# Decoder step with gated linear attention and a product-key expert lookup

A Trainium2 kernel in raw Bass, and a series of changes to it. Each change is traced through the code, then its result is given.

The kernel first builds one list, `PLAN`, of numbered events, and the sync, scalar, vector and tensor engines each walk it in order, acting on the events that concern them. Projection jobs rotate through three PSUM banks of `PJ`; `pj_done` tells the scalar or vector engine that a bank is full, and `pj_act` or `pj_dve` tells the tensor engine that it is free again. A "choice" normalises a query, scores it against two key sets and picks 16 expert rows; GpSimd then gathers those rows into rings of `UB` = 6 and `VB` = 8 buffers. For each of 32 passes the vector engine forms 16 dot products with the u rows, the scalar engine applies gelu, and the tensor engine sums the weighted v rows in groups of four. Semaphore counts, many of them derived from places in `PLAN`, order the work across engines.

## The inputs

The reference program's inputs, by name, type and shape:

~~~text
x_prompt: float32 [1, 512, 1024]
x_sample: float32 [8, 1, 1024]
state_gla: float32 [1, 8, 4, 128, 256]
p_prompt: float32 [1, 1, 512, 256]
p_sample: float32 [1, 8, 1, 256]
w_in: float32 [1, 1024, 7184]
w_s: float32 [1, 8, 128, 128]
b_s: float32 [1, 8, 128]
ln_v_g: float32 [1, 1024]
ln_v_b: float32 [1, 1024]
w_gk: float32 [1, 16, 512]
b_gk: float32 [1, 512]
gla_norm_g: float32 [1, 256]
w_br_a: float32 [1, 1024, 1024]
w_br_b: float32 [1, 1024, 1024]
w_o: float32 [1, 1024, 1024]
ln1_g: float32 [1, 1024]
ln1_b: float32 [1, 1024]
peer_wq: float32 [1, 1024, 2048]
peer_keys: float32 [1, 8, 2, 128, 128]
peer_u: float32 [1, 16384, 1024]
peer_v: float32 [1, 16384, 1024]
ln2_g: float32 [1, 1024]
ln2_b: float32 [1, 1024]
w_pe: float32 [1, 256, 1024]
w_pg: float32 [1, 1024, 1024]
~~~

## The kernel

This version passes the check below. Parts that the changes do not touch are left out, as marked.

~~~python
import math
from contextlib import ExitStack
import concourse.bass as bass
from concourse import mybir
F32 = mybir.dt.float32
U32 = mybir.dt.uint32
ALU = mybir.AluOpType
ACT = mybir.ActivationFunctionType
AX = mybir.AxisListType
D = 1024
T, S = 512, 8
N = T + S
NT = T // 128
KC = D // 128
G = 8
H, DK, DV, RANK = 4, 128, 256, 16
PH, NK, TOPK = 8, 128, 16
SLOTS = PH * TOPK
EPS = 1e-5
ALPHA = 2.0 ** 0.25
TAU = 16.0
NEG = -3.0e38
BC = 256
BLOCKS = [f"{name}{i}" for name, width in (("q", H * DK), ("k", H * DK), ("v", D), ("va", D), ("ua", D), ("r", D),
                                           ("ga", D), ("gb", D), ("bra", D), ("brb", D)) for i in range(width // BC)]
TILES = ((0, 1), (2, 3, NT))
NG = (256, 256 + S)
CW = 256 + S
RING = 3
ROUTE_PARTS = 7
AHEAD = 4
UB, VB = 6, 8
LAG = 4
PAIR = 2 * TOPK
ITERS = NT * PH
SAMPLE_ROUTES_AT = 21
SAMPLE_DOTS_AT, SAMPLE_SUMS_AT = 26, 28
REST_AT = {0: 18, 1: 20, 2: 27, NT: 30}
def group(j):
    return 0 if j < 2 else 1
def rows(j):
    return 128 if j < NT else S
def cols(j):
    return slice(128 * j, 128 * j + rows(j))
def local(j):
    return slice(128 * (j % 2), 128 * (j % 2) + 128) if j < NT else slice(256, CW)
def columns(g, name):
    return [("job", g, name, i, c) for i in range(2 if name in ("q", "k") else 4) for c in range(2)]
def natural(g, name, i):
    return [("job", g, name, i, j) for j in TILES[g]]
def weave(a, b):
    out, done = [], 0
    for i, e in enumerate(a):
        out.append(e)
        upto = (i + 1) * len(b) // len(a)
        out += b[done:upto]
        done = upto
    return out
def mixers(g):
# ... lines 60 to 83 left out
    ua = columns(g, "ua")
    vln = [("vln", j, part) for j in TILES[g] for part in range(2)]
    out += weave(ua, vln)
    out += weave(columns(g, "ga"), [("job", g, "z", half, j) for j in TILES[g] for half in range(2)])
    out += columns(g, "bra")
    return out
def out_rows(g):
    return [("job", g, "wo", i, j) for i in range(4) for j in TILES[g]]
def queries(g):
    return [("job", g, "wq", i, j) for i in range(PH) for j in TILES[g]]
def cost(e):
    if e[0] == "job":
        return {"low": 1.5, "decay": 1.0, "wo": 3.8, "wq": 3.8, "att": 1.2, "o": 1.6, "kv": 1.0, "ot": 1.0, "z": 2.0,
                "outer": 1.4, "os": 3.2, "sk": 1.0, "t1": 1.0, "t2": 1.0}.get(e[2], 3.6)
    return 1.0
def spread_over(events, first, last):
    table, total, run = {}, sum(cost(e) for e in events), 0.0
    start = first[0] * TOPK + first[1]
    n = last[0] * TOPK + last[1] - start + 1
    for e in events:
        at = start + min(int(run / total * n), n - 1)
        table.setdefault(divmod(at, TOPK), []).append(e)
        run += cost(e)
    return table
def turn(g, name, j):
    return [("job", g, name, half, j) for half in range(2)]
def rest(j):
    return turn(1, "t2", j) + [("job", 1, w, s, j) for s in range(4) for w in ("pg", "pe")]
def choice(j, h):
    parts = [("route", j, h, part) for part in range(ROUTE_PARTS)]
    return parts[:2] + [("q turn", j, h), ("scores", j, h)] + parts[2:]
def choices_at():
    table = {}
    def put(events, step, slots):
        for e, k in zip(events, slots):
            table.setdefault(divmod(TOPK * step + k, TOPK), []).append(e)
    for r in range(1, ITERS):
        if r == 1:
            put(choice(0, 1), -1, (1, 2, 2, 3, 4, 5, 6, 7, 8))
        elif r == 2:
            put(choice(0, 2), -1, (9, 10, 11, 12, 13, 14, 16, 18, 20))
        elif r - 3 in range(SAMPLE_ROUTES_AT - 1, SAMPLE_ROUTES_AT + 2):
            put(choice(*divmod(r, PH)), r - 3, (8, 9, 10, 11, 12, 13, 14, 15, 15))
        elif r == 2 * PH:
            put(choice(*divmod(r, PH)), r - 3, (7, 9, 10, 11, 13, 15, 16, 18, 20))
        else:
            put(choice(*divmod(r, PH)), r - 3, (2, 4, 8, 9, 12, 14, 16, 18, 20))
    for half in range(2):
        put(choice(NT, half), SAMPLE_ROUTES_AT + half, (0, 1, 2, 3, 4, 5, 6, 7, 7))
    put([("samples",)], SAMPLE_ROUTES_AT + 1, (7,))
    return table
def plan():
    x1 = [[("x1", j, part) for part in range(2)] for j in range(NT + 1)]
    wo, wq = out_rows(0), queries(0)
    out = mixers(0) + wo[:7] + x1[0][:1] + wo[7:] + x1[0][1:] + turn(0, "t1", 0) + wq[:1]
    out += choice(0, 0)
    out += x1[1] + turn(0, "t1", 1) + wq[1:2]
    second = out_rows(1) + [e for j in TILES[1] for e in x1[j]]
    second += [e for j in TILES[1] for e in turn(1, "t1", j)]
    wq2 = queries(1)
    behind = spread_over(wq[2:] + mixers(1) + second + wq2[:1], (-1, 0), (13, 6))
    behind.update(spread_over(wq2[1:], (13, 10), (15, 15)))
    for j, at in REST_AT.items():
        for k, e in enumerate(rest(j)):
            behind.setdefault((at, k + 2), []).append(e)
            if e[2] == "pe":
                behind.setdefault((at, k + 4), []).append(("take", e))
    choices = choices_at()
    for n in range(-1, ITERS + 2):
        for k in range(TOPK if n <= ITERS else LAG):
            if n == SAMPLE_DOTS_AT and k % 2 == 0:
                out.append(("sample dot", k // 2))
            if n == SAMPLE_SUMS_AT and k == 0:
                out.append(("sample weights",))
            if n == SAMPLE_SUMS_AT and k in (6, 7, 14, 15):
                out.append(("job", 1, "ssum", k % 2, k // 8))
            if n == SAMPLE_SUMS_AT + 1 and k in (5, 7):
                out.append(("x2", NT, k // 2 - 2))
            if n + 1 < ITERS:
                out.append(("dots", n + 1, k))
            if PH < n < ITERS and n % PH == 1 and k in (5, 7):
                out.append(("x2", n // PH - 1, k // 2 - 2))
            if n in range(ITERS) and k == 1:
                out.append(("gelu", n))
            if n in range(ITERS) and k == 3:
                out.append(("weights", n))
                if n % 2:
                    out.append(("spread", n // 2))
            d = TOPK * (n - 1) + k - 3 - LAG
            if d % 4 == 0 and d in range(ITERS * TOPK):
                out.append(("sums", *divmod(d, TOPK)))
            b = (TOPK * (n - SAMPLE_DOTS_AT) + k + 1) // 2
            if k % 2 and b in range(S):
                out += [("job", 1, "row", b, s) for s in range(2)]
            out += choices.get((n, k), [])
            out += behind.get((n, k), [])
    out += [("x2", NT - 1, part) for part in range(2)]
    out += [x for e in rest(NT - 1) for x in ((e, ("take", e)) if e[2] == "pe" else (e,))]
    return out
PLAN = plan()
JOB = {e: n for n, e in enumerate(e for e in PLAN if e[0] == "job")}
ON_DVE = ("kv", "ot", "outer", "brb", "z", "bra", "wo", "pe", "row", "ssum")
ACT_DONE = {e: n + 1 for n, e in enumerate(e for e in JOB if e[2] not in ON_DVE)}
DVE_DONE = {e: n + 1 for n, e in enumerate(e for e in JOB if e[2] in ON_DVE)}
JOB_AT = list(JOB)
BANKS = 3
FIRST = 32 - S
def stream_of(g):
    order = [(name, 2 if name in ("q", "k") else 4) for name in ("q", "k", "v", "r", "gb", "brb", "va", "ua", "ga", "bra")]
    out = [(g, name, i) for name, n in order for i in ((2, 3, 0, 1) if name == "gb" else range(n))]
    out += [(g, "wo", i, half) for i in range(2) for half in range(2)]
    return out + [(g, "wq", i, half) for i in range(PH // 2) for half in range(2)]
STREAM = stream_of(0) + stream_of(1)
AT = {b: s for s, b in enumerate(STREAM)}
def last_job(b):
    return max(n for e, n in JOB.items() if e[1:3] == b[:2] and e[3] // (2 if b[1] in ("wo", "wq") else 1) == b[2])
def numbers(keys):
    return {k: n for n, k in enumerate(keys)}
ROUTE = numbers(e[1:3] for e in PLAN if e[0] == "route" and e[3] == 0)
LN = numbers(e[:2] for e in PLAN if e[0] in ("vln", "x1", "x2") and e[2] == 0)
X2 = numbers(e[1] for e in PLAN if e[0] == "x2" and e[2] == 0)
REST = numbers(e[4] for e in PLAN if e[0] == "job" and e[2:4] == ("pe", 3))
PT_IN = {j: sum(16 if i == NT else 128 for i in list(REST)[:REST[j] + 1]) for j in REST}
U_SAMPLE, V_SAMPLE = (SAMPLE_DOTS_AT + 1) * TOPK, (SAMPLE_SUMS_AT - 1) * TOPK
def u_number(n, k):
    before = k // 2 + 1 if n == SAMPLE_DOTS_AT + 1 else S if n > SAMPLE_DOTS_AT else 0
    return n * TOPK + k + before
def u_sample(b):
    return U_SAMPLE + 3 * b
def v_number(n, k):
    before = 4 * (1 + k // 8) if n == SAMPLE_SUMS_AT - 1 else S if n >= SAMPLE_SUMS_AT else 0
    return n * TOPK + k + before
def v_sample(b):
    return V_SAMPLE + b % 4 + 12 * (b // 4)
def tokens_of(k):
    return 8 * (k % 4) + k // 4
def decoder_step(nc, x_all, x_t, state, p_t, w_blk, w_gkl, w_gk, b_gk, ws_t, ws0, b_s, lnv_g, lnv_b, gn_g,
                 w_o, ln1_g, ln1_b, w_q, keys_t, u_tab, v_tab, ln2_g, ln2_b, w_pe, w_pg,
                 y_all, st_p, st_s, cv_p, cv_s):
    with ExitStack() as ctx:
        def sem(name):
            return ctx.enter_context(nc.semaphore(name))
        def tensor(name, shape, dt=F32):
            return ctx.enter_context(nc.sbuf_tensor(name, shape, dt))
        WORDS = 51944
# ... lines 229 to 231 left out
        placed = []
        def at(off, *shape, dtype=F32):
            n = math.prod(shape)
            assert off + n <= WORDS, (off, n)
            placed.append(off)
            t = nc.alloc_sbuf_tensor_at(f"at{off}_{len(placed)}", [128, *shape], dtype, offset=base + 4 * off)
            return t[(slice(None),) * (1 + len(shape))]
        place = [0]
        def room(n):
            place[0] += n
            return place[0] - n
        def take(*shape):
            return at(room(math.prod(shape)), *shape)
        TW = KC * CW
        O_RING = room(RING * 2048)
        ring = [at(O_RING + 2048 * i, KC, BC) for i in range(RING)]
        ring_wide = [at(O_RING + 2048 * i, KC // 2, 512) for i in range(RING)]
        keysT = take(2 * PH, NK)
        O_X1 = room((NT + 1) * D)
        x1 = at(O_X1, NT + 1, D)
        O_LNA = room(2 * D)
        lna_g, lna_b = at(O_LNA, D), at(O_LNA + D, D)
        qS = at(O_LNA, 2, 256)
        ln2g, ln2b = take(D), take(D)
        wsT = take(G, 128)
        Sst = take(H, DV)
        gkl, wgk = take(CW)[0:RANK], take(H * DK)[0:RANK]
        gl = take(KC, RANK)
        bsrow = take(G * 128)[0:1]
        ubuf = [take(D) for _ in range(UB)]
        vbuf = [take(D) for _ in range(VB)]
        wpadV = [take(PAIR, 32) for _ in range(2)]
        Q = [take(PH, 256) for _ in range(2)]
        onehot = take(2, TOPK, TOPK)
        scores = onehot.rearrange("p a b c -> p (a b c)")[:, 0:2 * NK].rearrange("p (a b) -> p a b", a=2)
        cand = onehot.rearrange("p a b c -> p (a b c)")[:, 2 * NK:2 * NK + TOPK * TOPK]
        qT = take(2, 128)
        O_X, O_QK, O_R = room(TW), room(TW), room(TW)
        xT, qkT, rT = (at(o, KC, CW) for o in (O_X, O_QK, O_R))
        gbT, x1T, uaT = qkT, qkT, rT
        O_L = room(2592)
        logT, gaT = at(O_L, H, CW), at(O_L, KC, CW)
        Ep, Em = at(O_L + H * CW, H, 128), at(O_L + H * CW + 512, H, 128)
        o_at = O_L + H * CW
        oN = [at(o_at, H, DV), at(O_X1 + 2 * D, H, DV)]
        attS, knat = at(o_at + 1024, 2, 128), at(o_at + 1280, 2, 128)
        knatS = at(o_at + 1024, H, 128)[0:S]
        kpad = at(O_L, S, 128)[0:S]
        S0 = at(O_X1 + 2 * D, S, DV)
        mask, ones = take(128), take(128)
        aP = take(128)
        assert place[0] == WORDS, place[0]
        wpg = [at(O_RING, KC, 512), at(O_QK, KC, 512)]
        sg, pT = at(O_RING + 4096, D), at(O_RING + 5120, 2, 128)
        wpe = at(O_X, 2, D)
        x2T = at(O_L, KC, 128)
        idxS, gatesS = at(O_L + 1024, 2, TOPK, dtype=U32), at(O_L + 1056, 2, TOPK)
        idxT, gateT = at(O_L + 1088, PAIR, dtype=U32), at(O_L + 1120, PAIR)
        wpad = at(O_L + 1280, S, S)
        hS, aS = (at(O_L + 1344 + S * i, S) for i in range(2))
        hS2 = at(O_L + 1376, 2, S)
        def values(j):
            return x1[:, 2 + j % 2, :] if j < NT else x1[:, NT, :]
        def q_of(j, h):
            return Q[j % 2][:, h, :] if j < NT else qS[:, h, :]
# ... lines 297 to 299 left out
        wgt, wT = tensor("wgt", [128, 2, PAIR]), tensor("wT", [128, 2, PAIR])
        idxV = [tensor(f"idxV{i}", [128, PAIR], U32) for i in range(4)]
        vals, e12 = (tensor(n, [128, 2, TOPK]) for n in ("vals", "e12"))
        abf = vals
# ... lines 304 to 322 left out
        Y = ctx.enter_context(nc.psum_tensor("Y", [128, 2, 512], F32))
        PJ = ctx.enter_context(nc.psum_tensor("PJ", [128, BANKS, 512], F32))
        R = ctx.enter_context(nc.psum_tensor("R", [128, 512], F32))
        XD = ctx.enter_context(nc.psum_tensor("XD", [128, 1024], F32))
# ... lines 327 to 351 left out
        def _(sp):
            def load_block(s):
                b = STREAM[s]
                if s >= RING:
                    sp.wait_ge(pj_done, last_job(STREAM[s - RING]) + 1)
                if b[1] == "wo":
                    sp.dma_start(ring_wide[s % RING], w_o[b[2]][:, 4 * b[3]:4 * b[3] + 4, :]).then_inc(blk_in[s % RING], 16)
                elif b[1] == "wq":
                    sp.dma_start(ring_wide[s % RING], w_q[b[2]][:, 4 * b[3]:4 * b[3] + 4, :]).then_inc(blk_in[s % RING], 16)
                else:
                    sp.dma_start(ring[s % RING], w_blk[BLOCKS.index(f"{b[1]}{b[2]}")]).then_inc(blk_in[s % RING], 16)
            def load_v_norm():
                sp.dma_start(lna_g, lnv_g.partition_broadcast(128)).then_inc(lnv_in, 16)
                sp.dma_start(lna_b, lnv_b.partition_broadcast(128)).then_inc(lnv_in, 16)
            def load_p(j):
                if j == NT:
                    sp.dma_start(pT[:, :, 0:S], p_t[:, :, cols(j)]).then_inc(pt_in, 16)
                    return
                for c in range(2):
                    natural_order = p_t[:, c, cols(j)].rearrange("p (j b i) -> p b j i", j=4, b=4)
                    for b in range(4):
                        sp.dma_start(pT[:, c, 32 * b:32 * b + 32].rearrange("p (j i) -> p j i", j=4),
                                     natural_order[:, b]).then_inc(pt_in, 16)
# ... lines 375 to 394 left out
            for s, b in enumerate(STREAM):
                both.setdefault(last_job(b), []).append(s)
            rest_order = list(REST)
            for e in PLAN:
                if e[0] == "job":
# ... lines 400 to 402 left out
                    if e == ("job", 0, "ga", 3, 1):
                        sp.wait_ge(pj_done, JOB[e] + 1)
                        sp.dma_start(xT, x_t[:, :, 256:N]).then_inc(x2_in, 16)
                    if e == ("job", 1, "wq", PH - 1, NT):
                        sp.wait_ge(pj_done, JOB[e] + 1)
                        for i in range(2):
# ... lines 409 to 430 left out
                    if e[2:4] == ("pe", 3):
# ... lines 432 to 439 left out
                        else:
                            natural_order = y_all[cols(j), :].rearrange("(j c i) d -> c j i d", j=4, c=4)
                            for c in range(4):
                                sp.dma_start(natural_order[c], x1[32 * c:32 * c + 32, j, :]).then_inc(y_out, 16)
                elif e[0] == "vln" and e[2] == 1:
                    j = e[1]
                    if j >= 3:
# ... lines 447 to 458 left out
            sp.wait_ge(y_out, 16 * (4 * NT + 1))
        @block.gpsimd
        def _(pool):
            pool.memset(ident[:, :], 0.0).then_inc(pool_chain, 1)
            pool.memset(mask, 1.0).then_inc(pool_chain, 1)
            pool.memset(ones, 1.0).then_inc(const_ok, 1)
            pool.memset(qpad[:, :, :], 0.0).then_inc(const_ok, 1)
            pool.iota(iotau[:, :], pattern=[[1, TOPK]], base=0, channel_multiplier=0).then_inc(pool_chain, 1)
            pool.wait_ge(pool_chain, 3)
            pool.tensor_copy(iota16[:, :], iotau[:, :]).then_inc(const_ok, 1)
            pool.affine_select(out=ident[:, :], in_=ident[:, :], compare_op=ALU.not_equal, fill=1.0, base=0,
                               pattern=[[-1, 128]], channel_multiplier=1).then_inc(const_ok, 1)
            pool.affine_select(out=mask, in_=mask, compare_op=ALU.is_ge, fill=0.0, base=0,
                               pattern=[[1, 128]], channel_multiplier=-1).then_inc(const_ok, 1)
            def gather_u(m, rows_of):
                if m >= UB:
                    pool.wait_ge(u_used, m - UB + 1)
                pool.indirect_dma_start(ubuf[m % UB], None, u_tab, bass.IndirectOffsetOnAxis(rows_of, 0)).then_inc(
                    u_in[m % UB], 16)
            def gather_v(m, rows_of):
                if m >= VB:
                    pool.wait_ge(v_used, m - VB + 1)
                pool.indirect_dma_start(vbuf[m % VB], None, v_tab, bass.IndirectOffsetOnAxis(rows_of, 0)).then_inc(
                    v_in[m % VB], 16)
            for n in range(-1, ITERS + 2):
                if n + 1 < ITERS:
                    pool.wait_ge(route_ok, ROUTE[divmod(n + 1, PH)] + 1)
                if n == SAMPLE_DOTS_AT:
                    pool.wait_ge(ids_ok, 2)
                for k in range(TOPK if n <= ITERS else LAG):
                    if n == SAMPLE_DOTS_AT and k % 2 == 0:
                        gather_u(u_sample(k // 2), idxT[:, FIRST + k // 2:FIRST + k // 2 + 1])
                    if n + 1 < ITERS:
                        gather_u(u_number(n + 1, k), idx[:, (n + 1) % AHEAD, k:k + 1])
                    m, i = divmod(TOPK * (n - 1) + k - LAG, TOPK)
                    if m not in range(ITERS):
                        continue
                    if i == 0:
                        pool.wait_ge(idxv_ok, m // 2 + 1)
                    if m == SAMPLE_SUMS_AT - 1 and i % 8 == 0:
                        for b in range(i // 2, i // 2 + 4):
                            gather_v(v_sample(b), idxT[:, FIRST + b:FIRST + b + 1])
                    g = tokens_of(m % 2 * TOPK + i)
                    gather_v(v_number(m, i), idxV[m // 2 % 4][:, g:g + 1])
        @block.scalar
        def _(act):
            chain = [0]
            def link(ins):
                chain[0] += 1
                ins.then_inc(act_chain, 1)
                act.wait_ge(act_chain, chain[0])
            def evacuate(e):
                _, g, name, i, c = e if len(e) == 5 else (*e, None)
                ng = NG[g]
                src = PJ[:, JOB[e] % BANKS, :]
                act.wait_ge(pj_done, JOB[e] + 1)
                if name == "low":
                    act.activation(gkl[:, 0:ng], src[0:RANK, 0:ng], ACT.Copy).then_inc(pj_act, 1)
                elif name == "decay":
                    act.activation(logT[:, i, 0:ng], src[:, 0:ng], ACT.Identity, bias=bgk[:, i:i + 1]).then_inc(pj_act, 1)
                elif name in ("q", "k"):
                    act.activation(qkT[:, (0 if name == "q" else H) + 2 * i + c, 0:ng], src[:, 0:ng], ACT.Copy,
                                   scale=DK ** -0.5 if name == "q" else 1.0).then_inc(pj_act, 1)
                elif name == "r":
                    if (i, c) == (0, 0):
                        act.wait_ge(mid_ok, g + 1)
                    act.activation(rT[:, 2 * i + c, 0:ng], src[:, 0:ng], ACT.Silu).then_inc(pj_act, 1)
                elif name == "gb":
# ... lines 527 to 534 left out
                elif name == "va":
                    p = rows(c)
                    if g and i == 0:
                        act.wait_ge(s0_out, 16 * H)
                    act.activation(values(c)[0:p, BC * i:BC * i + BC], src[0:p, 0:BC], ACT.Gelu_apprx_tanh).then_inc(pj_act, 1)
                elif name == "wq":
# ... lines 541 to 546 left out
                    if g:
                        act.wait_ge(qt_done, ROUTE[c - 2, PH - 1] + 1)
                    act.activation(q_of(c, i), src[:, 0:256], ACT.Copy).then_inc(pj_act, 1)
                elif name == "att":
# ... lines 551 to 567 left out
            def soft_logs(g):
                act.wait_ge(pj_act, ACT_DONE["job", g, "decay", H - 1])
                tmp, src = rT[:, 0:H, 0:NG[g]], logT[:, :, 0:NG[g]]
                link(act.activation(tmp, src, ACT.Abs))
                link(act.activation(tmp, tmp, ACT.Exp, scale=-1.0))
                act.activation(tmp, tmp, ACT.Ln, bias=1.0).then_inc(soft_part, 1)
# ... lines 574 to 590 left out
            def head_outputs(j, first, n, p, src):
                for i in range(n):
                    last = act.activation(oN[j % 2][0:p, first + i, :], src[0:p, i * DV:(i + 1) * DV], ACT.Square,
                                          accum_out=ss[0:p, j % 2, first + i:first + i + 1])
                link(last)
                act.activation(oN[j % 2][0:p, first:first + n, :], src[0:p, 0:n * DV].rearrange("p (a b) -> p a b", a=n),
                               ACT.Copy).then_inc(pj_act, 1)
            def route(j, h, part):
                r, q = ROUTE[j, h], q_of(j, h)
                if part == 0:
                    act.wait_ge(varr_ok, r + 1)
                    act.activation(sdR[:, :], mvR[:, :, 1:2].rearrange("p a b -> p (a b)"), ACT.Sqrt).then_inc(sdr_ok, 1)
                elif part == 1:
                    act.wait_ge(nmr_ok, r + 1)
                    for i in range(2):
                        half = q[:, 128 * i:128 * i + 128]
                        act.activation(half, half, ACT.Identity, scale=rsR[:, i:i + 1],
                                       bias=mvR[:, i, 0:1]).then_inc(qn_ok, 1)
                elif part == 5:
                    act.wait_ge(exp_in, r + 1)
                    act.activation(ex[:, :], top[:, :], ACT.Exp, bias=soft[:, 0:1],
                                   accum_out=soft[:, 1:2]).then_inc(exp_ok, 1)
            def turned(j, h):
                r = ROUTE[j, h]
                act.wait_ge(qt_done, r + 1)
                act.activation(qT, R[:, 0:256].rearrange("p (a b) -> p a b", a=2), ACT.Copy).then_inc(qt_ok, 1)
            def take_scores(j, h):
                r = ROUTE[j, h]
                act.wait_ge(s_done, r + 1)
                if r:
                    act.wait_ge(route_ok, r)
                act.activation(scores, R[:, 256:512].rearrange("p (a b) -> p a b", a=2), ACT.Copy).then_inc(sc_ok, 1)
            def spread(m):
                act.wait_ge(w_ok, m + 1)
                if m >= 2:
                    act.wait_ge(v_used, v_number(2 * m - 3, TOPK - 1) + 1)
                act.wait_ge(ap_ok, 2)
                for j in range(4):
                    b = slice(32 * j, 32 * j + 32)
                    dst = wpadV[m % 2].rearrange("p a b -> p (a b)").rearrange("p (c x) -> p c x", c=4)
                    last = act.activation(dst[b, :, 8 * j:8 * j + 33 * 7 + 1:33],
                                          wT[b, m % 2, :].rearrange("p (c i) -> p c i", c=4), ACT.Copy)
                last.then_inc(wpv_ok, 1)
            act.wait_ge(small_in, 32)
            for e in PLAN:
# ... lines 636 to 648 left out
                elif what in ("vln", "x1", "x2") and args[1] == 0:
                    p, i = rows(args[0]), int(what == "x2")
                    act.wait_ge(var_ok, LN[what, args[0]] + 1)
                    act.activation(sd[i][0:p, :], mv[i][0:p, 1:2], ACT.Sqrt).then_inc(sd_ok, 1)
                elif what == "route":
# ... lines 654 to 668 left out
        def _(v):
            chain = [0]
            def count(ins):
                chain[0] += 1
                ins.then_inc(dve_chain, 1)
            def link(ins):
                count(ins)
                v.wait_ge(dve_chain, chain[0])
# ... lines 677 to 681 left out
            def constants():
                v.wait_ge(ws_in, 16)
                v.wait_ge(row_in, 48)
                v.tensor_tensor(wsT, wsT, mask.unsqueeze(1).broadcast_to([128, G, 128]), ALU.mult).then_inc(cst_v, 1)
                v.tensor_copy(bs0[:, :, :], bsrow.rearrange("p (a b) -> p a b", a=G)[:, :, 0:1].broadcast_to(
                    [1, G, S])).then_inc(cst_v, 1)
                v.tensor_tensor(dg[:, :, :], ident[0:S, 0:S].unsqueeze(1).broadcast_to([S, G, S]),
                                w00[:, :].unsqueeze(2).broadcast_to([S, G, S]), ALU.mult).then_inc(cst_v, 1)
            def scan(g):
                v.wait_ge(soft_part, g + 1)
                ng = NG[g]
                link(v.scalar_tensor_tensor(out=logT[:, :, 0:ng], in0=logT[:, :, 0:ng], scalar=0.0, in1=rT[:, 0:H, 0:ng],
                                            op0=ALU.min, op1=ALU.subtract))
                for j in TILES[g][:2]:
                    for h in range(H):
                        c = logT[:, h, local(j)]
                        count(v.tensor_tensor_scan(c, ones, c, 0.0, ALU.mult, ALU.add))
                v.wait_ge(dve_chain, chain[0])
                def column(c):
                    return logT[:, :, c:c + 1].rearrange("p a b -> p (a b)")
                j0, j1 = TILES[g][:2]
                for j in (j0, j1):
                    m = column(128 * (j % 2) + 63)
                    count(v.tensor_scalar(mid[:, j, 0, :], m, -1.0 / TAU, None, ALU.mult))
                    count(v.tensor_scalar(mid[:, j, 1, :], m, 1.0 / TAU, None, ALU.mult))
                if g:
                    count(v.tensor_copy(fac[:, NT, :], column(63)))
                count(v.tensor_tensor(fac[:, j1, :], column(255), column(191), ALU.subtract))
                link(v.tensor_tensor(fac[:, j0, :], column(127), column(63), ALU.subtract))
                link(v.tensor_tensor(fac[:, j0, :], fac[:, j0, :], column(191), ALU.add))
                v.sem_inc(mid_ok, 1)
# ... lines 713 to 727 left out
            def output_norm(j):
                p = rows(j)
                v.wait_ge(pj_act, ACT_DONE["job", group(j), "o", 1, j] if j < NT else ACT_DONE["job", 1, "os", H - 1, NT])
                v.tensor_scalar(ss[0:p, j % 2, :], ss[0:p, j % 2, :], 1.0 / DV, EPS, ALU.mult, ALU.add).then_inc(ms_ok, 1)
                v.wait_ge(sdo_ok, j + 1)
                link(v.reciprocal(ss[0:p, j % 2, :], sdO[0:p, :]))
                v.tensor_tensor(oN[j % 2][0:p], oN[j % 2][0:p], ss[0:p, j % 2, :].unsqueeze(2).broadcast_to([p, H, DV]),
                                ALU.mult).then_inc(on_ok, 1)
            def sample_head(h):
                v.wait_ge(pj_act, ACT_DONE["job", 1, "sk", 0, NT])
                v.wait_ge(e_ok, NT + 1)
                if h:
                    v.wait_ge(pj_done, JOB["job", 1, "os", h - 1, NT] + 1)
                v.tensor_tensor(kpad, knatS[:, h, :].unsqueeze(1).broadcast_to([S, S, 128]),
                                ident[0:S, 0:S].unsqueeze(2).broadcast_to([S, S, 128]), ALU.mult).then_inc(kpad_ok, 1)
                v.tensor_copy(qpad[:, :, :].rearrange("p a b -> p (a b)")[:, 0:S * S:S + 1],
                              qkT[:, h, 256:CW]).then_inc(kpad_ok, 1)
            def layernorm(what, j, part):
                p, i = rows(j), int(what == "x2")
                t = values(j)[0:p] if what == "vln" else x1[0:p, j, :]
                if part == 0:
                    if what == "vln":
                        v.wait_ge(pj_act, ACT_DONE["job", group(j), "va", 3, j])
                    elif what == "x1":
                        v.wait_ge(pj_dve, DVE_DONE["job", group(j), "wo", 3, j])
                    elif j == NT:
                        v.wait_ge(pj_dve, DVE_DONE["job", 1, "ssum", 1, 1])
                    else:
                        v.wait_ge(y_done, j + 1)
# ... lines 757 to 772 left out
                v.scalar_tensor_tensor(out=t, in0=t, scalar=rs[i][0:p, 0:1], in1=shift[0:p], op0=ALU.mult,
                                       op1=ALU.add).then_inc(done, 1)
            def combine(e):
                _, g, name, i, c = e
                src, n = PJ[:, JOB[e] % BANKS, :], DVE_DONE[e]
# ... lines 778 to 826 left out
                if name == "row":
# ... lines 828 to 837 left out
                    return
                if name == "ssum":
                    t = x1[0:S, NT, 512 * i:512 * i + 512]
                    if c:
                        v.wait_ge(pj_dve, DVE_DONE["job", 1, "ssum", i, 0])
                    v.scalar_tensor_tensor(out=t, in0=t, scalar=1.0 if c else ALPHA, in1=src[0:S, :], op0=ALU.mult,
                                           op1=ALU.add).then_inc(pj_dve, 1)
# ... lines 845 to 868 left out
            def top16(vals16, inds16, src):
                link(v.max(vals16[:, 0:8], src))
                link(v.max_index(inds16[:, 0:8], vals16[:, 0:8], src))
                link(v.match_replace(src, vals16[:, 0:8], src, NEG))
                link(v.max(vals16[:, 8:16], src))
                link(v.max_index(inds16[:, 8:16], vals16[:, 8:16], src))
            def route(j, h, part):
                p, r, q = 128, ROUTE[j, h], q_of(j, h)
                if part == 0:
                    last = h if j < NT else 4 * h + 3
                    v.wait_ge(pj_act, ACT_DONE["job", group(j), "wq", last, j])
# ... lines 880 to 883 left out
                    v.tensor_scalar(mvR[0:p, :, 1:2], mvR[0:p, :, 1:2], EPS, None, ALU.add).then_inc(varr_ok, 1)
                elif part == 1:
                    v.wait_ge(sdr_ok, r + 1)
                    link(v.reciprocal(rsR[0:p, :], sdR[0:p, :]))
                    mean = mvR[:, :, 0:1].rearrange("p a b -> p (a b)")
                    v.scalar_tensor_tensor(out=mean, in0=mean, scalar=-1.0, in1=rsR[:, :], op0=ALU.mult,
                                           op1=ALU.mult).then_inc(nmr_ok, 1)
                elif part == 2:
                    v.wait_ge(sc_ok, r + 1)
                    top16(vals[0:p, 0, :], inds[0:p, 0, :], scores[0:p, 0, :])
                elif part == 3:
                    top16(vals[0:p, 1, :], inds[0:p, 1, :], scores[0:p, 1, :])
                    v.tensor_copy(indf[0:p], inds[0:p])
                elif part == 4:
                    link(v.tensor_tensor(cand[0:p].rearrange("p (a b) -> p a b", a=TOPK),
                                         vals[0:p, 0, :].unsqueeze(2).broadcast_to([p, TOPK, TOPK]),
# ... lines 900 to 902 left out
                    v.sem_inc(exp_in, 1)
                elif part == 5:
                    v.tensor_scalar(abu[0:p, 0, :], topi[0:p], 4, None, ALU.logical_shift_right)
                    link(v.tensor_scalar(abu[0:p, 1, :], topi[0:p], 15, None, ALU.bitwise_and))
# ... lines 907 to 913 left out
                else:
                    v.wait_ge(exp_ok, r + 1)
                    link(v.reciprocal(soft[0:p, 2:3], soft[0:p, 1:2]))
                    m = (j * PH + h) % AHEAD
                    gate_out, idx_out = (gates[:, m, :], idx[:, m, :]) if j < NT else (gatesS[:, h, :], idxS[:, h, :])
                    v.tensor_scalar(gate_out[0:p], ex[0:p, :], soft[0:p, 2:3], None, ALU.mult)
                    link(v.scalar_tensor_tensor(out=idx_out[0:p], in0=e12[0:p, 0, :], scalar=float(NK),
                                                in1=e12[0:p, 1, :], op0=ALU.mult, op1=ALU.add))
                    v.sem_inc(route_ok, 1)
                    if j < NT and h % 2:
                        pair = (j * PH + h) // 2
                        if pair >= 4:
                            v.wait_ge(v_used, v_number(2 * (pair - 4) + 1, TOPK - 1) + 1)
                        v.transpose(idxV[pair % 4][:, :], idx[:, m - 1:m + 1, :].rearrange("p a b -> p (a b)")).then_inc(
                            idxv_ok, 1)
            def dot(n, k):
                m = u_number(n, k)
                if n % PH == 0 and k == 0:
                    v.wait_ge(x1_ok, n // PH + 1)
                    link(v.tensor_copy(XD[:, :], x1[:, n // PH, :]))
                v.wait_ge(u_in[m % UB], 16 * (m // UB + 1))
                t = ubuf[m % UB]
                v.tensor_tensor_reduce(out=t, in0=t, in1=XD[:, :], scale=1.0, scalar=0.0, op0=ALU.mult,
                                       op1=ALU.add, accum_out=hraw[:, n % 2, k:k + 1]).then_inc(u_used, 1)
                if k == TOPK - 1:
                    v.wait_ge(u_used, m + 1)
                    v.sem_inc(h_ok, 1)
            def weights(n):
                m, part = n // 2, slice(n % 2 * TOPK, n % 2 * TOPK + TOPK)
                v.wait_ge(g_ok, n + 1)
                link(v.tensor_tensor(wgt[:, m % 2, part], hact[:, n % 2, :], gates[:, n % AHEAD, :], ALU.mult))
                if n % 2:
                    if m >= 2:
                        v.wait_ge(wpv_ok, m - 1)
                    v.transpose(wT[:, m % 2, :], wgt[:, m % 2, :]).then_inc(w_ok, 1)
            for e in PLAN:
                what, args = e[0], e[1:]
                if what == "job":
                    if e in DVE_DONE and e[2] not in ("row", "pe"):
                        combine(e)
                    if e[2] == "att":
                        v.wait_ge(pj_done, JOB[e] + 1)
                        v.tensor_tensor(attS, PJ[:, JOB[e] % BANKS, 0:256].rearrange("p (a b) -> p a b", a=2),
                                        mask.unsqueeze(1).broadcast_to([128, 2, 128]), ALU.mult).then_inc(att_ok, 1)
                elif what == "take":
                    combine(args[0])
                elif what == "scan":
                    scan(*args)
                    if args[0] == 0:
                        constants()
                elif what == "decays":
                    decayed(*args)
                elif what == "rms":
                    output_norm(*args)
                elif what == "head":
                    sample_head(*args)
                elif what in ("vln", "x1", "x2"):
                    layernorm(*e)
                elif what == "route":
                    route(*args)
                elif what == "dots":
                    dot(*args)
                elif what == "weights":
                    weights(*args)
                elif what == "samples":
                    v.transpose(idxT, idxS.rearrange("p a b -> p (a b)")).then_inc(ids_ok, 1)
                    v.transpose(gateT, gatesS.rearrange("p a b -> p (a b)")).then_inc(ids_ok, 1)
                    link(v.memset(wpad, 0.0))
                elif what == "sample dot":
                    for half in range(2):
                        combine(("job", 1, "row", args[0], half))
                elif what == "sample weights":
                    v.wait_ge(gs_ok, 1)
                    v.wait_ge(ids_ok, 2)
                    v.tensor_tensor(wpad.rearrange("p a b -> p (a b)")[:, 0:S * S:S + 1], aS, gateT[:, FIRST:32],
                                    ALU.mult).then_inc(wpad_ok, 1)
        @block.tensor
        def _(pe):
            mm = nc.tensor.matmul
            def block_of(*b):
                s = AT[b]
                pe.wait_ge(blk_in[s % RING], 16 * (s // RING + 1))
                return s % RING
            def job(e):
# ... lines 998 to 1000 left out
                if n >= BANKS:
                    if JOB_AT[n - BANKS] in ACT_DONE:
                        pe.wait_ge(pj_act, ACT_DONE[JOB_AT[n - BANKS]])
                    else:
                        pe.wait_ge(pj_dve, DVE_DONE[JOB_AT[n - BANKS]])
                if name == "low":
                    pe.wait_ge(gl_in, 16)
                    if g:
                        pe.wait_ge(x2_in, 16)
                    for k in range(KC):
                        if g == 0 and k % 2 == 0:
                            pe.wait_ge(x_in[k // 2], 16)
                        last = mm(out[0:RANK, 0:ng], gl[:, k, :], xT[:, k, 0:ng], start=k == 0, stop=k == KC - 1)
# ... lines 1014 to 1127 left out
                else:
                    src = {"bra": uaT, "brb": rT}.get(name, xT)
                    if name == "bra":
                        pe.wait_ge(pj_dve, DVE_DONE["job", g, "z", 1, TILES[g][-1]])
                    elif name == "brb":
                        pe.wait_ge(pj_dve, DVE_DONE["job", g, "ot", 1, TILES[g][-1]])
                    w = ring[block_of(g, name, i)]
                    for k in range(KC):
# ... lines 1136 to 1141 left out
            def turn_queries(j, h):
                r, q = ROUTE[j, h], q_of(j, h)
                pe.wait_ge(qn_ok, 2 * r + 2)
                if r:
                    pe.wait_ge(sc_ok, r)
                for i in range(2):
                    last = nc.tensor.transpose(R[:, i * 128:i * 128 + 128], q[:, 128 * i:128 * i + 128], ident[:, :])
                last.then_inc(qt_done, 1)
            def make_scores(j, h):
# ... lines 1151 to 1161 left out
                last.then_inc(s_done, 1)
            def sums(n, k):
                d = n * TOPK + k
                j, first, final = n // PH, d % SLOTS == 0, d % SLOTS == SLOTS - 4
# ... lines 1166 to 1198 left out
def kernel(**inputs):
# ... lines 1200 to 1203 left out
    def chunked(w, width):
        r, c = w.shape
        return w.reshape(r // 128, 128, c // width, width).transpose(2, 1, 0, 3)
# ... lines 1207 to 1247 left out
    for name, t in ins.items():
        arrays[f"in_{name}"] = np.ascontiguousarray(t)
        aps.append(nc.dram_tensor(f"in_{name}", t.shape, F32, kind="ExternalInput").ap())
    for name, shape in outs.items():
        aps.append(nc.dram_tensor(f"out_{name}", shape, F32, kind="ExternalOutput").ap())
# ... lines 1253 to 1260 left out
~~~

## The check

Each version is built for the chip and then run in the instruction-level simulator with its race detector on. The run must end, and the outputs must be finite and agree with the reference within bounds. A version can fail by a data race (a PSUM bank conflict among them), a semaphore race, a deadlock, NaN or inf, wrong values, a read of memory that it has not written, or a refusal by the build. The simulator fills memory that was never written with NaN and refuses most reads of bytes that still belong to an earlier tile.

## Change 1, to the kernel above

~~~diff
--- before.py
+++ after.py
@@ -177,8 +177,9 @@
                 out += [("job", 1, "row", b, s) for s in range(2)]
             out += choices.get((n, k), [])
             out += behind.get((n, k), [])
-    out += [("x2", NT - 1, part) for part in range(2)]
-    out += [x for e in rest(NT - 1) for x in ((e, ("take", e)) if e[2] == "pe" else (e,))]
+        if n + 1 < ITERS:
+            out.append(("gelu", n + 1))
+    out += [("x2", NT - 1, part) for part in range(2)] + rest(NT - 1)
     return out
 PLAN = plan()
 JOB = {e: n for n, e in enumerate(e for e in PLAN if e[0] == "job")}
~~~

The change queues a ("gelu", n + 1) event after each step's slots while leaving the ("gelu", n) event at slot 1, and appends rest(NT - 1) without its ("take", e) events. Two things are to be checked: whether every "pe" job of the last tile gets the combine that its pj_dve count stands for, and whether g_ok and h_ok still count one gelu per pass.

`rest(NT - 1)` holds four "pe" jobs. The vector loop runs combine at a job's own place only when `e[2] not in ("row", "pe")`, and for "pe" through "take", which the new tail lacks. Four increments of `pj_dve` are missing, so `pe.wait_ge(pj_dve, DVE_DONE[JOB_AT[n - BANKS]])` of the third "pg" job, three places behind the first "pe", cannot pass. That fault lies at the very end of `PLAN`.

Far earlier, step -1 closes with ("gelu", 0), and step 0 has ("gelu", 0) again at slot 1. `dot` raises `h_ok` once per pass, and that one count serves both. Both write the `hact[:, 0, :]` that weights(0) reads. The only printed wait on `g_ok` is in `weights`, first met at slot 3, so no semaphore carries the first write's end back to the scalar engine before the second. The race detector stops there.

The pair is meant to store equal values, yet a chip is harmed too: `g_ok` reaches 2 on pass 0, so weights(1) can read `hact[:, 1, :]` before its gelu.

Verdict: it fails with a data race.

Result: the version failed with a data race.

~~~text
RaceCondition: Single-core race (core 0)
WRITE(hact) without proper synchronization with prior op WRITE(hact) which is Activation instruction #137, but this WRITE is only synchronized with Activation instructions through #133.
Prior Instruction I-4927 : ACT Activation wait:S[h_ok]>=1 out=[dt.float32@hact_set:[[32, 128], [1, 16]]] in=[dt.float32@hraw_set:[[32, 128], [1, 16]], 0, 1, 0] func=ActivationFunctionType.Gelu_apprx_tanh  update:S[g_ok]++1
Current Instruction I-4929 : ACT Activation wait:S[h_ok]>=1 out=[dt.float32@hact_set:[[32, 128], [1, 16]]] in=[dt.float32@hraw_set:[[32, 128], [1, 16]], 0, 1, 0] func=ActivationFunctionType.Gelu_apprx_tanh  update:S[g_ok]++1
~~~

## Change 2, to the kernel above

~~~diff
--- before.py
+++ after.py
@@ -127,7 +127,7 @@
         elif r == 2 * PH:
             put(choice(*divmod(r, PH)), r - 3, (7, 9, 10, 11, 13, 15, 16, 18, 20))
         else:
-            put(choice(*divmod(r, PH)), r - 3, (2, 4, 8, 9, 12, 14, 16, 18, 20))
+            put(choice(*divmod(r, PH)), r - 3, (5, 7, 8, 10, 12, 14, 16, 18, 20))
     for half in range(2):
         put(choice(NT, half), SAMPLE_ROUTES_AT + half, (0, 1, 2, 3, 4, 5, 6, 7, 7))
     put([("samples",)], SAMPLE_ROUTES_AT + 1, (7,))
~~~

The change moves the first four events of an ordinary choice, route parts 0 and 1, "q turn" and "scores", from slots 2, 4, 8, 9 to 5, 7, 8, 10. Two things are to be checked: whether R, mvR and scores are free of the previous choice when each event writes them, and whether no wait on qn_ok, sc_ok or route_ok depends on an event queued behind it.

An ordinary choice starts in step r - 3, and the one before it has its last three parts in that step's slots 0, 2 and 4 or, ahead of choice(3, 2), has ended in the step before. Part 0 now sits in slot 5, behind all of them. With r as the `ROUTE` number, the previous choice's part 2 awaited `sc_ok` r; its `take_scores` stands behind `turned` and part 1 on the scalar queue, which the Trainium skill's PSUM page calls strict FIFO. So `mvR` has been read when part 0 rewrites it. `turn_queries` awaits `sc_ok` r as well, so both halves of `R` are free. `scores` shares memory with `onehot`, and `take_scores` awaits `route_ok` r, raised by part 6 in slot 4.

For the waits, part 1 in slot 7 raises `qn_ok` ahead of "q turn", which keeps slot 8. `take_scores` in slot 10 needs the `route_ok` of slot 4, and part 2 in slot 12 needs the `sc_ok` of slot 10. No event moves earlier, so each "wq" job that part 0 awaits stays ahead of it. Parts 2 to 6 keep their slots, so GpSimd's `route_ok` waits are untouched.

Verdict: it passes the check.

Result: the version passed the check.

## Change 3, to the kernel above

~~~diff
--- before.py
+++ after.py
@@ -480,7 +480,7 @@
                     pool.wait_ge(v_used, m - VB + 1)
                 pool.indirect_dma_start(vbuf[m % VB], None, v_tab, bass.IndirectOffsetOnAxis(rows_of, 0)).then_inc(
                     v_in[m % VB], 16)
-            for n in range(-1, ITERS + 2):
+            for n in range(-1, ITERS + 1):
                 if n + 1 < ITERS:
                     pool.wait_ge(route_ok, ROUTE[divmod(n + 1, PH)] + 1)
                 if n == SAMPLE_DOTS_AT:
~~~

The change ends the GpSimd gather loop one step earlier, at n = ITERS, while the plan and the other engines keep their steps. Two things are to be checked: whether the remaining steps still issue every gather_u that the dots and sample rows read, and whether they issue every gather_v up to v_number(ITERS - 1, TOPK - 1) that sums awaits on v_in.

`gather_u` for a pass is issued only under `if n + 1 < ITERS`, so its last pass, 31, falls in step 30, and the sample rows fall in step 26. Both steps lie inside `range(-1, ITERS + 1)`, so every dot keeps its row.

`gather_v` trails by `LAG`. At step 32, `divmod(TOPK * (n - 1) + k - LAG, TOPK)` gives pass 30, rows 12 to 15, for k below 4, then pass 31, rows 0 to 11. Rows 12 to 15 of pass 31 belonged to the four slots of step 33. `v_number(31, 12)` is 496 + 12 + 8 = 516, which is `vbuf[4]` and that buffer's 65th gather. Only 64 are issued, so `v_in[4]` ends at 1024, short of 65 * 16 = 1040.

The plan still has step 33, where k = 3 gives d = 508, sums(31, 12). The tensor engine stops there, and GpSimd's loop is over, so nothing can add. This is tile 3's final group (508 % 128 = 124), so layernorm stays at `y_done` 4, the scalar engine stays at `var_ok` 15 for the last "x2", and all of them wait for ever.

Verdict: it deadlocks.

Result: the version deadlocked.

~~~text
DeadlockException: Deadlock detected!
simulate(): machine quiescent with 14 timeline(s) still parked — deadlock:
  Core 0: PE is stuck at I-15446 (EventSemaphore, just before kernel.py:1181): v_in4 (Sem175) is 1024 and must be >= 1040. Everything found on this core that adds to it has run; PL I-4617 (DMACopy, kernel.py:481) is the last in program order.
  Core 0: ACT is stuck at I-5865 (Activation, kernel.py:652): var_ok (Sem147) is 14 and must be >= 15. DVE I-10364 (TensorScalarPtr, kernel.py:762) would add 1, but comes 4 in
~~~

## Change 4, to the kernel above

~~~diff
--- before.py
+++ after.py
@@ -949,14 +949,12 @@
             for e in PLAN:
                 what, args = e[0], e[1:]
                 if what == "job":
-                    if e in DVE_DONE and e[2] not in ("row", "pe"):
+                    if e in DVE_DONE and e[2] != "row":
                         combine(e)
                     if e[2] == "att":
                         v.wait_ge(pj_done, JOB[e] + 1)
                         v.tensor_tensor(attS, PJ[:, JOB[e] % BANKS, 0:256].rearrange("p (a b) -> p a b", a=2),
                                         mask.unsqueeze(1).broadcast_to([128, 2, 128]), ALU.mult).then_inc(att_ok, 1)
-                elif what == "take":
-                    combine(args[0])
                 elif what == "scan":
                     scan(*args)
                     if args[0] == 0:
~~~

The change has the vector engine run combine for a "pe" job at the job's own place in PLAN and ignore the later "take" events. Two things are to be checked: whether pj_dve still rises in the order that DVE_DONE numbers the "pe", "row" and "ssum" jobs, and whether the tensor and scalar engines can finish what that combine awaits without later vector work.

`rest(j)` places the four "pe" jobs at slots 5, 7, 9 and 11 of steps 18, 20, 27 and 30, with tile 3's at the end. `DVE_DONE` numbers jobs by place in `PLAN`. Row jobs and their "sample dot" events span (25, 15) to (26, 14), ssum is in step 28, and the other `ON_DVE` names end by (13, 6). No other vector job falls inside a run of "pe" jobs, so `pj_dve` rises in numbered order.

The ten jobs of a tile alternate "pg" and "pe" after two "t2". With `BANKS` = 3, a "pe" job awaits the job three places back, a "pg" or the first "t2", both evacuated by the scalar engine; the first two "pg" await a job older than the tile's or the second "t2", and the last two a "pe" whose combine is already queued. The sums ahead of a "pe" job at slot k draw on `gather_v` up to slot k. The `gather_u` calls before those await `u_used` six gathers back, which are dots standing earlier in `PLAN`. The `route_ok` of step n comes no later than step n - 1, and weights and spread no later than slot 3. Nothing waits on vector work behind the combine.

Verdict: it passes the check.

Result: the version passed the check.
